# A change to a kernel

A Trainium2 kernel in raw Bass. Each change is traced through the code before it is run; then its result is given, and at the end why.

## The inputs

From the reference program:

~~~python
D_MODEL = 1024
BATCH = 1
SEQ = 512
DEPTH = 2
N_A_LAYERS = DEPTH // 2
N_B_LAYERS = DEPTH - N_A_LAYERS
D_FF = 4 * D_MODEL
NORM_EPS = 1e-6
NEG = -1e30
DIFF_HEAD_DIM = 64
DIFF_HEADS = D_MODEL // (2 * DIFF_HEAD_DIM)
Q_BLOCK = 128
REL_BUCKETS = 32
REL_MAX_DIST = 128
REL_HEADS = 2 * DIFF_HEADS
NSA_HEAD_DIM = 64
NSA_HEADS = D_MODEL // NSA_HEAD_DIM
NSA_KV_HEADS = 4
NSA_GROUP = NSA_HEADS // NSA_KV_HEADS
CMP_LEN = 32
CMP_STRIDE = 16
CMP_HIDDEN = 256
SLC_LEN = 64
SLC_TOPK = 16
SLC_FORCED_LOCAL = 2
FORCE_BONUS = 1e4
WINDOW = 512
NSA_Q_BLOCK = 32
NSA_IN_COLS = NSA_HEADS * NSA_HEAD_DIM + 3 * NSA_HEADS
KV_COLS = 6 * NSA_KV_HEADS * NSA_HEAD_DIM
DEPTH_2 = 1
D_MIX = D_MODEL
SSD_WIDTH = D_MIX // 2
SSD_HEAD_DIM = 64
SSD_HEADS = SSD_WIDTH // SSD_HEAD_DIM
SSD_GROUPS = 2
SSD_STATE = 128
SSD_CONV = 4
SSD_CHUNK = 128
ATTN_WIDTH = D_MIX // 4
ATTN_HEAD_DIM = 64
ATTN_HEADS = ATTN_WIDTH // ATTN_HEAD_DIM
ATTN_BLOCK = 128
CONV_KERNEL = 31
N_EXPERT_GROUPS = 4
def setup_inputs(seed=0):
    out = dict(first_inputs(seed))
    for name, value in second_inputs(seed + 1).items():
        if name != "x":
            out[name + "_2"] = value
    return out
def setup_inputs(seed=0):
    import zlib
    import numpy as np
    out = dict(_drawn_inputs(seed))
    spreads = {}
    factors = {'attn_norm': 4.241,
     'a_subln': 5.806,
     'kv_ada_b': 6.801,
     'kv_norm': 8.0,
     'cmp_pos': 4.323,
     'norm_mix_g_2': 5.763,
     'ssd_conv_b_2': 6.833,
     'ssd_d_2': 64.0,
     'ssd_norm_g_2': 8.0,
     'fox_f_bias_2': 48.872,
     'fox_norm_g_2': 8.0,
     'cm_conv_b_2': 8.0,
     'cm_ln_g_2': 8.0,
     'cm_ln_b_2': 8.0,
     'norm_ffn_g_2': 5.463,
     'b_router_group_2': 8.0,
     'b_router_expert_2': 8.0,
     'final_norm_g_2': 8.287}
    for name, (base, spread) in spreads.items():
        noise = np.random.default_rng([zlib.crc32(name.encode()), seed]).standard_normal(out[name].shape)
        drawn = base * np.exp(spread * noise) if base else spread * noise
        out[name] = __import__('jax').numpy.asarray(drawn.astype(out[name].dtype))
    for name, factor in factors.items():
        out[name] = (out[name] * factor).astype(out[name].dtype)
    return out
~~~

## The kernel

This version passes the check below. Parts that the changes do not touch are left out, as marked.

~~~python
import math
from contextlib import ExitStack
import numpy as np
import concourse.bass as bass
from concourse import mybir
F32 = mybir.dt.float32
I32 = mybir.dt.int32
U32 = mybir.dt.uint32
ACT = mybir.ActivationFunctionType
ALU = mybir.AluOpType
AX = mybir.AxisListType
P = 128
T = 512
NT = T // P
D = 1024
KT = D // P
# ... lines 17 to 28 left out
EXPERTS, EGROUPS, EPG = 32, 4, 8
D_EXP = 512
OVER = 11
# ... lines 32 to 41 left out
    at = 0
# ... lines 43 to 51 left out
    at = 0
# ... lines 53 to 65 left out
CON = {}
def con_plan():
    at = 0
# ... lines 69 to 72 left out
        CON[name] = (at, n)
# ... lines 74 to 77 left out
    def __init__(self, eng, sem, base=0):
        self.eng, self.sem, self.base, self.n = eng, sem, base, 0
# ... lines 80 to 92 left out
    def sem(self, name):
        s = self.stack.enter_context(self.nc.semaphore(name))
        self.sems.append(s)
        return s
# ... lines 97 to 101 left out
def fl(m, name, rows=P):
    at, n = VEC[name]
    return m.vec[0:rows, at:at + n]
def con(m, name, rows=P):
    at, n = CON[name]
    return m.con[0:rows, at:at + n]
# ... lines 108 to 132 left out
    at, n = STREAM[name]
# ... lines 134 to 138 left out
    return dve.scalar_tensor_tensor(w, w, 1.0, row, ALU.mult, ALU.mult, accum_out=out)
# ... lines 140 to 146 left out
def phase_start(nc, m):
    at, n = STREAM["ada_a"]
    with Phase(nc) as ph:
        sem = ph.sem
# ... lines 151 to 157 left out
        with nc.Block(no_gpsimd_drain=True) as block:
            @block.sync
            def _(sp):
                sp.dma_start(m.vec[:], m.d_vec).then_inc(small, 16)
                sp.dma_start(m.con[:], m.d_con).then_inc(consts, 16)
# ... lines 163 to 166 left out
            def _(act):
# ... lines 168 to 172 left out
                act.activation(crow.rearrange("p (b n) -> p b n", b=2), m.ps[:, 1:3, :], ACT.Copy).then_inc(cond_ok, 1)
                act.wait_ge(xin, 16)
                for k in range(KT):
                    act.activation(m.hT[:, k, :], m.xT[:, k, :], ACT.Square).then_inc(sqd, 1)
# ... lines 177 to 186 left out
            def _(dve):
# ... lines 188 to 208 left out
                for k in range(0, KT, 2):
                    dve.wait_ge(sqd, k + 2)
                    dve.tensor_tensor(m.hT[:, k, :], m.hT[:, k, :], m.hT[:, k + 1, :], ALU.add).then_inc(paired, 1)
# ... lines 212 to 225 left out
            def _(pe):
# ... lines 227 to 236 left out
                for k in range(0, KT, 2):
                    pe.wait_ge(paired, k // 2 + 1)
                    for j in range(NT):
                        last = pe.matmul(m.ps[:, 3 + j, 0:1], m.hT[:, k, j * P:(j + 1) * P], m.ones[:, 0:1],
# ... lines 241 to 248 left out
        sums = st
# ... lines 250 to 252 left out
def diagonal(m, dve, out, st):
    return dve.tensor_tensor(out.rearrange("p (i q) -> p i q", i=NT), con(m, "ident")[:, None, :].to_broadcast([P, NT, P]),
# ... lines 255 to 257 left out
        last = pe.matmul(out[:, i:i + 1], sq[:, i * P:(i + 1) * P], m.ones[:, 0:1], start=True, stop=True)
    return last
class Squares:
    def __init__(self, m, first):
        self.acc = m.hT[:, first + 2, :]
        self.last = m.hT[:, first + 1, :]
        self.at = lambda j: self.acc if j == 0 else m.hT[:, first + j % 2, :]
# ... lines 265 to 283 left out
def spread_rows(m, pe, out, st):
    for i in range(NT):
        ins = pe.matmul(out[:, i * P:(i + 1) * P], st[:, i:i + 1].to_broadcast([P, P]), con(m, "ident"),
                        start=True, stop=True)
    return ins
def keep_busy(m, pe, bank, n):
    for _ in range(n):
        pe.matmul(m.ps[:, bank, 0:P], con(m, "ident"), con(m, "ident"), start=True, stop=True)
def scale_rows(m, dve, outs, scaled, tiles=range(KT)):
# ... lines 293 to 296 left out
def shift_rows(act, outs, scaled, h_ok):
    for j, (shift, out) in enumerate(outs):
        for k in range(KT):
            act.wait_ge(scaled, KT * j + k + 1)
            act.activation(out[:, k, :], out[:, k, :], ACT.Identity, bias=shift[:, k:k + 1]).then_inc(h_ok, 1)
def blocks(a):
    return a.rearrange("p (i q) -> p i q", i=NT)
# ... lines 304 to 312 left out
def phase_diff(nc, m):
    at, _ = STREAM["diff"]
# ... lines 315 to 333 left out
    ident, flip = con(m, "ident"), con(m, "flip")
    rows = (3, 2, 1, 0)
    place = lambda h, i, mm: 8 * h + 2 * rows.index(i) + mm
    heads = DIFF_HEADS
    with Phase(nc) as ph:
        sem = ph.sem
        (proj, q_sb, k_sb, v_sb, score, biased, expd, inv, part, comb, tr, tr_a, tr_d, vtr, v_tok, pv, o_sb, hsq,
         hsum, mod_done, chn, hs, h_ok, var_in, rooted) = (
            sem(x) for x in ("proj", "q_sb", "k_sb", "v_sb", "score", "biased", "expd", "inv", "part", "comb", "tr", "tr_a",
                             "tr_d", "vtr", "v_tok", "pv", "o_sb", "hsq", "hsum", "mod_done",
                             "chn", "hs", "h_ok", "var_in", "rooted"))
        outs = [(m.mod0[:, 0:8], m.hT)]
# ... lines 346 to 349 left out
        with nc.Block(no_gpsimd_drain=True) as block:
# ... lines 351 to 364 left out
            def _(pe):
                def project_first():
# ... lines 367 to 369 left out
                    for k in range(KT):
                        pe.wait_ge(h_ok, k + 1)
                        for j in (0, 2, 1):
                            ins = pe.matmul(m.ps[:, 2 + j, :], w[:, k, j * P:(j + 1) * P], m.hT[:, k, :],
# ... lines 374 to 376 left out
                def project(h, j, k0, k1):
# ... lines 378 to 389 left out
                    for k in range(k0, k1):
                        last = pe.matmul(m.ps[:, 2 + j, :], w[:, k, j * P:(j + 1) * P], m.hT[:, k, :],
# ... lines 392 to 394 left out
                def v_rows(h):
                    pe.wait_ge(v_sb, h + 1)
                    pe.wait_ge(q_sb, h + 1)
                    for i in range(NT):
                        last = pe.transpose(m.ps[:, 2, i * P:(i + 1) * P], vs[:, i * P:(i + 1) * P], ident)
# ... lines 400 to 418 left out
                def finish(h):
                    pe.wait_ge(comb, 4 * h + 4)
                    for c, kts in enumerate(turned):
# ... lines 422 to 425 left out
                        for kt in kts:
                            for i in range(kt, NT):
                                last = pe.transpose(m.ps[:, landing[c], o:o + P],
                                                    ex[:, 0, off[i] + kt * P:off[i] + (kt + 1) * P], flip)
# ... lines 430 to 469 left out
            def _(act):
                def q_evac(h):
                    act.wait_ge(proj, 3 * h + 1)
                    act.activation(blocks(qs[:, h % 2, :]), blocks(m.ps[:, 2, :])[:, :, ::-1], ACT.Copy, scale=SCALE
                                   ).then_inc(q_sb, 1)
                def v_evac(h):
# ... lines 476 to 478 left out
                    act.activation(vs, m.ps[:, 4, :], ACT.Copy).then_inc(v_sb, 1)
                def vt_evac(h):
# ... lines 481 to 483 left out
                    act.activation(vt[:, h % 2, :], m.ps[:, 2, :], ACT.Copy).then_inc(v_tok, 1)
# ... lines 485 to 490 left out
                def output(h):
                    act.wait_ge(pv, h + 1)
                    act.activation(oT[:, h, :], m.ps[:, 4, :], ACT.Copy).then_inc(o_sb, 1)
# ... lines 494 to 496 left out
                shift_rows(act, outs, hs, h_ok)
# ... lines 498 to 500 left out
                for h in range(heads):
# ... lines 502 to 512 left out
                    for c in (0, 2):
# ... lines 514 to 516 left out
                        act.activation(aT[:, koff[c]:koff[c] + width[c]], m.ps[:, landing[c], 0:width[c]], ACT.Copy
# ... lines 518 to 524 left out
            def _(dve):
# ... lines 526 to 541 left out
                def first_rows(c):
# ... lines 543 to 550 left out
                    scale_rows(m, dve, outs, hs, (2 * c, 2 * c + 1))
# ... lines 552 to 560 left out
                scale_rows(m, dve, outs, hs, range(4))
# ... lines 562 to 596 left out
def phase_residual(nc, m, name, actT, gate, gains, parts=(), silu=()):
    at, n = STREAM[name]
# ... lines 599 to 601 left out
    flat_h = m.hT[:].rearrange("p k t -> p (k t)")
# ... lines 603 to 605 left out
    p1_all = m.tmp[:, 0:4 * H]
    u2, u3, u4 = (m.tmp[:, 4 * H + H * j:5 * H + H * j] for j in range(3))
    results = [m.tmp[:, 7 * H:8 * H], m.rs[:, 0:H], m.rs[:, H:2 * H]]
    b11, b12, b21, b22 = actT[:, 0:4, 0:H], actT[:, 0:4, H:T], actT[:, 4:8, 0:H], actT[:, 4:8, H:T]
    def quarters(p):
        c, q = pairs[p]
        w = m.ring[:, (at + c) % RING, :].rearrange("p (k n) -> p k n", k=8)
        lo, hi = slice(q * P, (q + 1) * P), slice(256 + q * P, 256 + (q + 1) * P)
# ... lines 614 to 622 left out
    with Phase(nc) as ph:
        sem = ph.sem
# ... lines 625 to 630 left out
        with nc.Block(no_gpsimd_drain=True) as block:
# ... lines 632 to 709 left out
            def _(act):
# ... lines 711 to 714 left out
                for h in range(2):
                    act.wait_ge(prod, order_of("P1", 2 * h + 1))
                    act.activation(p1_all[:, 2 * H * h:2 * H * (h + 1)], m.ps[:, 2 * h, :], ACT.Copy).then_inc(p1_ok, 1)
# ... lines 718 to 727 left out
            def _(dve):
# ... lines 729 to 751 left out
                def joined(j, f, h, a, b, done):
                    r = results[j % 3]
                    dve.tensor_tensor(r, a, b, ALU.add).then_inc(done, 1)
                    x = m.xT[:, f, h * H:(h + 1) * H]
                    dve.wait_ge(done, j // 4 + 1)
# ... lines 757 to 800 left out
def phase_mlp(nc, m, name1, name2, shift, gate, cvec, mod_out, mod_bias, width, gains, inner=None):
    hid = m.big[:, :].rearrange("p (f t) -> p f t", f=32)
    tiles = width // P
    crow = m.tmp[:, 0:D]
    oflat = m.oT[:].rearrange("p k t -> p (k t)")
    H = T // 2
    PRODUCTS = 7
    at, n = STREAM[name1]
    fills = name1 == "mlp1_b"
    def modulation(dve, n, j0, j1, o, done, total):
# ... lines 811 to 813 left out
        for j in range(j0, min(j1, tiles)):
            w = m.ring[:, slot, j * D:(j + 1) * D]
            dve.scalar_tensor_tensor(w, w, 1.0, crow, ALU.mult, ALU.mult, accum_out=mod_out[:, o + j:o + j + 1]).then_inc(done, 1)
        if j1 == 4:
            dve.wait_ge(done, total)
# ... lines 819 to 823 left out
    p1, u2, u3, u4 = (m.tmp[:, 1024 + H * j:1024 + H * (j + 1)] for j in range(4))
    bank = dict(P1=0, P6=1, P5=2, P7=3, P2=4, P4=5, P3=6)
    b11, b12, b21, b22 = m.hT[:, 0:4, 0:H], m.hT[:, 0:4, H:T], m.hT[:, 4:8, 0:H], m.hT[:, 4:8, H:T]
# ... lines 827 to 839 left out
    def quarters(c, q):
        w = m.ring[:, chunk1(c)[0], :].rearrange("p (k n) -> p k n", k=8)
        lo, hi = slice(q * P, (q + 1) * P), slice(256 + q * P, 256 + (q + 1) * P)
# ... lines 843 to 847 left out
    flat_h = m.hT[:].rearrange("p k t -> p (k t)")
    v1, v2, v3, v4 = oflat[:, 3072:3584], oflat[:, 3584:4096], flat_h[:, 3072:3584], flat_h[:, 3584:4096]
    cres = m.rs[:]
    factors = m.tmp[:, 1024:1040].rearrange("p (f c) -> p f c", c=2)
    either = m.tmp[:, 1040:1044].rearrange("p (f c) -> p f c", c=2)
# ... lines 853 to 864 left out
    with Phase(nc) as ph:
        sem = ph.sem
        cond_in, cond_ok, mod_done, chn, zeroed, hs, h_ok = (sem(s) for s in (
            "cond_in", "cond_ok", "mod_done", "chn", "zeroed", "hs", "h_ok"))
# ... lines 869 to 879 left out
        outs = [(shift, m.hT)]
        with nc.Block(no_gpsimd_drain=True) as block:
            @block.gpsimd
            def _(pool):
                if not fills:
                    return
                pool.memset(m.zero[:], 0.0).then_inc(zeroed, 1)
                pool.wait_ge(zeroed, 1)
# ... lines 888 to 895 left out
            def _(pe):
                def product(i, name, a, b, k0=None):
                    for k in range(4):
                        if k0 is not None:
                            pe.wait_ge(h_ok, k0 + k + 1)
                        ins = pe.matmul(place(i, name), a[:, k, :], b[:, k, :], start=(k == 0), stop=(k == 3))
                    ins.then_inc(prod, 1)
                for k in range(KT):
                    ins = pe.matmul(m.ps[:, 5 + k // 4, (k % 4) * P:(k % 4 + 1) * P], cvec[:, k:k + 1].to_broadcast([P, P]),
                                    con(m, "ident"), start=True, stop=True)
# ... lines 906 to 1024 left out
            def _(act):
# ... lines 1026 to 1030 left out
                shift_rows(act, outs, hs, h_ok)
                act.wait_ge(cond_in, 1)
                act.activation(crow.rearrange("p (b n) -> p b n", b=2), m.ps[:, 5:7, :], ACT.Copy).then_inc(cond_ok, 1)
                for i, (c, q) in enumerate(pairs):
# ... lines 1035 to 1038 left out
                    act.activation(p1, place(i, "P1"), ACT.Copy).then_inc(p1_ok, 1)
# ... lines 1040 to 1047 left out
                for half in range(2):
# ... lines 1049 to 1051 left out
                    act.activation(v1, m.ps[:, bank["P1"], :], ACT.Copy).then_inc(v1_ok, 1)
# ... lines 1053 to 1068 left out
            def _(dve):
# ... lines 1070 to 1082 left out
                scale_rows(m, dve, outs, hs)
                dve.wait_ge(hs, KT)
                dve.sem_inc(scaled_ok, 1)
                dve.wait_ge(h_ok, KT)
# ... lines 1087 to 1159 left out
                def outputs(half):
                    ps = lambda name: m.ps[:, bank[name], :]
                    done = (lambda n: PRODUCTS * 15 + n) if half == 0 else (lambda n: PRODUCTS * 30 + 2 * n)
                    f = 4 * half
                    dve.wait_ge(v1_ok, half + 1)
                    dve.wait_ge(prod2, done(2))
                    dve.tensor_tensor(v2, v1, ps("P6"), ALU.add).then_inc(v2_ok, 1)
                    dve.wait_ge(v2_ok, half + 1)
                    dve.wait_ge(prod2, done(3))
                    dve.tensor_tensor(v4, v2, ps("P5"), ALU.add).then_inc(v4_ok, 1)
                    dve.wait_ge(prod2, done(4))
# ... lines 1171 to 1175 left out
                    dve.wait_ge(prod2, done(5))
# ... lines 1177 to 1179 left out
                    dve.wait_ge(prod2, done(6))
# ... lines 1181 to 1183 left out
                    dve.wait_ge(prod2, done(7))
# ... lines 1185 to 1216 left out
                    ins = dve.scalar_tensor_tensor(g, scale, 1.0, gain, ALU.add, ALU.mult)
                    if inner is not None:
                        c2.link(ins)
                        dve.tensor_tensor(g, g, inner, ALU.mult)
                if inner is not None:
                    dve.wait_ge(summed, 4)
                    c2.link(dve.tensor_copy(m.st[:, NT:2 * NT], sums_at[:, 0, :]))
                    dve.scalar_tensor_tensor(m.st[:, 0:NT], m.st[:, NT:2 * NT], EPS, sums_at[:, 1, :], ALU.mult, ALU.add
                                             ).then_inc(whole, 1)
                dve.wait_ge(rooted, 1)
                dve.reciprocal(m.st[:, 0:NT], m.st[:, 0:NT]).then_inc(inverse, 1)
                if inner is not None:
                    dve.wait_ge(rooted, 2)
                    dve.reciprocal(m.st[:, NT:2 * NT], m.st[:, NT:2 * NT])
def phase_cmp(nc, m):
    at, _ = STREAM["cmp"]
    b = m.big
    hkv = m.hkv
    kvc = b[:, 4096:8192].rearrange("p (s g t) -> p s g t", s=2, g=NSA_G)
    rp = b[:, 8192:8192 + 3968].rearrange("p (s j g n) -> p s j g n", s=2, j=16, g=NSA_G)
    hid = b[:, 12288:12800].rearrange("p (s h g n) -> p s h g n", s=2, h=2, g=NSA_G)
# ... lines 1238 to 1245 stand in the diff
                s, gp = j // 2, j % 2
                eng.wait_ge(kv, j + 1)
                src = m.ps[64 * par:64 * par + 64, j, :]
                op(kvc[0:64, s, 2 * gp + par, :], src).then_inc(split, 1)
                op(kvc[64:128, s, 2 * gp + par, 0:T - 1], src[:, 1:T]).then_inc(split, 1)
        with nc.Block(no_gpsimd_drain=True) as block:
            @block.sync
            def _(sp):
                prefetch(m, sp, "cmp")
            @block.gpsimd
            def _(pool):
                pool.memset(b[:, 12288:12800], 0.0).then_inc(zeroed, 1)
                pool.memset(m.vbd, 0.0).then_inc(zeroed, 1)
                pool.memset(m.kcB, 0.0).then_inc(zeroed, 1)
            @block.tensor
            def _(pe):
                chunk, full, v = ring_chunk(m, at)
                pe.wait_ge(full, v)
                keep_busy(m, pe, 5, 7)
                w = chunk.rearrange("p (k n) -> p k n", k=8)
                for j in range(4):
                    for k in range(KT):
                        pe.wait_ge(h_ok, k + 1)
# ... lines 1269 to 1280 stand in the diff
                pe.wait_ge(split, 16)
                for s in range(2):
                    chunk, full, v = ring_chunk(m, at + 1 + s)
                    pe.wait_ge(full, v)
                    w = chunk.rearrange("p (j h) -> p j h", j=16)
                    for h in range(2):
                        for j in range(16):
                            pe.wait_ge(posd, 16 * s + j + 1)
# ... lines 1289 to 1298 stand in the diff
                    last = pe.matmul(m.ps[:, 5, 0:P], w2k[:, h * P:(h + 1) * P], hid[:, 0, h, :, :],
                                     start=(h == 0), stop=(h == 1))
                last.then_inc(kc, 1)
                pe.wait_ge(act1, 5)
                for g in range(NSA_G):
                    for h in range(2):
                        last = pe.matmul(m.ps[0:32, 6, g * HD:(g + 1) * HD], hid[:, 1, h, g, :],
                                         w2v[:, h * HD:(h + 1) * HD], start=(h == 0), stop=(h == 1))
                last.then_inc(vc, 1)
            @block.scalar
            def _(act):
# ... lines 1310 to 1316 stand in the diff
                    act.activation(hid[:, i // 2, i % 2, :, 0:N_CMP],
                                   m.ps[:, i, 0:124].rearrange("p (g n) -> p g n", g=NSA_G),
                                   ACT.Gelu_apprx_tanh).then_inc(act1, 1)
            @block.vector
            def _(dve):
                scale_rows(m, dve, outs, hs)
                copies(dve, dve.tensor_copy, 0)
                dve.wait_ge(split, 16)
                pos = fl(m, "cmp_pos")
                for s in range(2):
# ... lines 1327 to 1334 stand in the diff
                    dve.tensor_copy(m.kcB.rearrange("p (g n) -> p g n", g=NSA_G)[64 * h:64 * h + 64, :, 32 * h:32 * h + 32],
                                    m.ps[64 * h:64 * h + 64, 5, 0:P].rearrange("p (g n) -> p g n", g=NSA_G)).then_inc(done, 1)
                dve.wait_ge(vc, 1)
                for r in range(NSA_R):
                    dve.tensor_copy(m.vbd.rearrange("p (g n) -> p g n", g=NSA_G)[32 * r:32 * r + 32, :, r * HD:(r + 1) * HD],
                                    m.ps[0:32, 6, 0:256].rearrange("p (g n) -> p g n", g=NSA_G)).then_inc(done, 1)
def phase_nsa(nc, m):
    at, _ = STREAM["nsa"]
    b = m.big
    take = lambda o, n: b[:, o:o + n]
    hkv = m.hkv
    qs = take(4096, 2048).rearrange("p (b s t) -> p b s t", b=2, s=2)
    kb = take(6144, 2048).rearrange("p (b s t) -> p b s t", b=2, s=2)
    vt = take(8192, 1024).rearrange("p (b k n) -> p b k n", b=2, k=NT)
    pcT = take(9216, 512)
    rel = take(9728, 2048).rearrange("p (r n) -> p r n", r=NSA_R)
    vT = m.rs[:]
    slot = lambda j: m.ring[:, (at + j) % RING, 1024:1024 + 2560].rearrange("p (h n) -> p h n", h=2)
    ex = [take(11776, 2560).rearrange("p (h n) -> p h n", h=2), slot(2)]
    aT = slot(3)
    t = m.tmp
    cs = t[:, 0:512].rearrange("p (i r n) -> p i r n", i=NT, r=NSA_R)
    stats = lambda o: t[:, o:o + 16].rearrange("p (s h i) -> p s h i", s=2, h=2)
    mx, sm, rc = stats(512), stats(528), stats(544)
    cm, cw = t[:, 560:576], t[:, 576:592]
    gates = m.gates.rearrange("p (i n) -> p i n", i=NT)
    ident, flip = con(m, "ident"), con(m, "flip")
# ... lines 1362 to 1367 left out
    rows = (3, 2, 1, 0)
    place = lambda n, i, h: 8 * n + 2 * rows.index(i) + h
    bank = lambda i, h: 2 * (i % 2) + h
# ... lines 1371 to 1373 left out
    with Phase(nc) as ph:
        sem = ph.sem
# ... lines 1376 to 1382 left out
        with nc.Block(no_gpsimd_drain=True) as block:
# ... lines 1384 to 1401 left out
            def _(pe):
                def piece(g, v, k0, k1):
# ... lines 1404 to 1420 left out
                    src = m.hT if j < 2 else hkv
# ... lines 1422 to 1425 left out
                def v_rows(g):
# ... lines 1427 to 1429 left out
                    for i in range(NT):
                        last = pe.transpose(m.ps[:, 7, i * P:(i + 1) * P], vT[:, i * P:(i + 1) * P], ident)
# ... lines 1432 to 1458 left out
                def transposes(n):
# ... lines 1460 to 1465 left out
                    for c, kts in enumerate(turned):
                        for h in range(2):
# ... lines 1468 to 1472 left out
                            for kt in kts:
                                for i in range(kt, NT):
                                    last = pe.transpose(m.ps[:, landing(c, h), o:o + P],
                                                        e[:, h, off[i] + kt * P:off[i] + (kt + 1) * P], flip)
                                    o += P
                            last.then_inc(tr, 1)
                def cmp_transposes(g):
                    pe.wait_ge(cready, g + 1)
                    pe.wait_ge(turned_in[0], 3 * (4 * g + 1) + 1)
                    for i in range(NT):
                        last = pe.transpose(m.ps[:, 4, i * P:(i + 1) * P], cs[:, i, :, :].rearrange("p r n -> p (r n)"), flip)
                    last.then_inc(ctr, 1)
                def apply(n):
# ... lines 1486 to 1491 left out
                    for kt in range(NT):
                        for h in range(2):
                            if kt < 3:
                                pe.wait_ge(turned_in[h], 3 * n + kt + 1)
                            last = pe.matmul(m.ps[64 * h:64 * h + 64, 6, kt * P:T], vt[:, g % 2, kt, br * HD:(br + 1) * HD],
                                             aT[:, h, koff[kt]:koff[kt] + T - kt * P],
                                             start=(br == 0 and kt == 0), stop=False, skip_group_check=True)
                    last.then_inc(pv, 1)
                    if br == 1:
                        pe.wait_ge(pct_sb, g + 1)
                        pe.matmul(m.ps[:, 6, :], m.vbd[:, 256 * g + p2 * P:256 * g + (p2 + 1) * P], pcT, start=False, stop=True,
                                  skip_group_check=True).then_inc(omm, 1)
                for v in range(3):
                    piece(0, v, 0, KT)
                scores(0, rows[0:2])
                scores(0, rows[2:4])
                piece(0, 3, 0, KT)
                v_rows(0)
                for n in range(units):
# ... lines 1511 to 1514 left out
                    if ahead:
                        scores(n + 1, rows[0:2])
# ... lines 1517 to 1520 left out
                    if ahead:
                        scores(n + 1, rows[2:4])
# ... lines 1523 to 1529 left out
            def _(act):
                def evac(g, v):
# ... lines 1532 to 1534 left out
                    if j < 2:
                        act.activation(blocks(qs[:, g % 2, j, :]), blocks(m.ps[:, spot(g, v), :])[:, :, ::-1], ACT.Copy, scale=SCALE
                                       ).then_inc(q_sb, 1)
                    else:
                        if j == 2 and g:
                            act.wait_ge(vtr, g)
                        act.activation(vT[64 * (j - 2):64 * (j - 2) + 64, :], m.ps[64:128, spot(g, v), :], ACT.Copy).then_inc(v_sb, 1)
                def v_evac(g):
                    act.wait_ge(vtr, g + 1)
                    act.activation(vt[:, g % 2, :, :], m.ps[:, 7, :].rearrange("p (k n) -> p k n", k=NT),
                                   ACT.Copy).then_inc(v_tok, 1)
# ... lines 1546 to 1554 left out
                exps(0, rows)
                evac(0, 3)
                v_evac(0)
                for n in range(units):
# ... lines 1559 to 1562 left out
                    if ahead:
                        exps(n + 1, rows)
# ... lines 1565 to 1569 left out
                    for c in range(3):
# ... lines 1571 to 1573 left out
                        act.activation(aT[:, 0, koff[c]:koff[c] + width[c]], m.ps[:, landing(c, 0), 0:width[c]],
                                       ACT.Copy).then_inc(tr_a, 1)
                    if v == 1:
# ... lines 1577 to 1579 left out
                        act.activation(pcT, m.ps[:, 4, :], ACT.Copy).then_inc(pct_sb, 1)
                    if v % 2 == 1:
                        p2 = v // 2
                        act.wait_ge(omm, 2 * g + p2 + 1)
                        act.activation(m.oT[:, 2 * g + p2, :], m.ps[:, 6, :], ACT.Copy).then_inc(o_sb, 1)
            @block.vector
            def _(dve):
# ... lines 1587 to 1606 left out
                def scale(n):
# ... lines 1608 to 1612 left out
                    dve.tensor_tensor(rc[:, n % 2, :, :], rc[:, n % 2, :, :],
                                      gates[:, :, c:c + 4:3].rearrange("p i h -> p h i"), ALU.mult).then_inc(inv, 1)
# ... lines 1615 to 1619 left out
                def cmp_max(g):
                    dve.wait_ge(cscore, g + 1)
                    neg = con(m, "cmp_neg").rearrange("p (i o n) -> p i o n", i=NT, o=1)
# ... lines 1623 to 1628 left out
                def cmp_weights(g):
# ... lines 1630 to 1632 left out
                    ok = con(m, "cmp_ok").rearrange("p (i o n) -> p i o n", i=NT, o=1)
                    c1.link(dve.tensor_tensor(g4(cw), g4(cw), gates[:, :, 12 * g:12 * g + 12:3], ALU.mult))
# ... lines 1635 to 1639 left out
                bias(0, rows)
                for n in range(units):
                    g, v = n // 4, n % 4
                    ahead, more = n + 1 < units, g + 1 < NSA_G
                    if ahead:
                        bias(n + 1, rows[0:2])
# ... lines 1646 to 1648 left out
                    if ahead:
                        bias(n + 1, rows[2:4])
# ... lines 1651 to 1661 left out
    at = 0
# ... lines 1663 to 1670 left out
    at, n = MIX[name]
    return m.big[:, at:at + n]
def phase_mix(nc, m):
    at, _ = STREAM["mix"]
# ... lines 1675 to 1683 left out
    sg = m.tmp[:, 0:1024].rearrange("p (j t) -> p j t", j=2)
# ... lines 1685 to 1689 left out
    btok = m.tmp[:, 0:256].rearrange("p (s n) -> p s n", s=2)
    er = m.tmp[:, 512:1536].rearrange("p (s n) -> p s n", s=2)
    prev = m.tmp[:, 1536:2048].rearrange("p (g n) -> p g n", g=2)
# ... lines 1693 to 1698 left out
    sqa = [m.tmp[:, 512 * j:512 * j + 512] for j in range(3)]
    sqb = m.tmp[:, 1536:2048]
# ... lines 1701 to 1712 left out
    ident, tri = con(m, "ident"), con(m, "tri_ones")[:, 0:P]
# ... lines 1714 to 1716 left out
    rows = (3, 2, 1, 0)
    turned = ((0,), (1,), (2, 3))
    place = lambda n, i, h: 8 * n + 2 * rows.index(i) + h
# ... lines 1720 to 1724 left out
    with Phase(nc) as ph:
        sem = ph.sem
        (hs, h_ok, x_spread, vrows, dtf_in, vread, tile_in, ev_a, u_in, padded, conv, sig, ready, expd, summed, ac, decayed,
         chn) = (sem(s) for s in (
            "hs", "h_ok", "x_spread", "vrows", "dtf_in", "vread", "tile_in", "ev_a", "u_in", "padded", "conv", "sig", "ready",
# ... lines 1730 to 1737 left out
        outs = [(m.mod2[:, 0:8], m.hT)]
        def tile_bank(n):
            return n % 4 if n < 12 else (n % 2 if n < 16 else 0)
        with nc.Block(no_gpsimd_drain=True) as block:
# ... lines 1742 to 1749 left out
            def _(pe):
                def piece(n, k0, k1):
# ... lines 1752 to 1769 left out
                    for k in range(k0, k1):
                        last = pe.matmul(m.ps[:, tile_bank(n), :], w[:, k, j * P:(j + 1) * P], m.hT[:, k, :],
# ... lines 1772 to 1779 left out
                def x_rows(n):
# ... lines 1781 to 1784 left out
                    for j in range(2):
                        last = pe.transpose(m.ps[:, 4, j * P:(j + 1) * P], xbc[:, 2 * g + j, c * P:(c + 1) * P], ident)
# ... lines 1787 to 1792 left out
                def b_rows(n):
                    g, c = steps[n]
                    pe.wait_ge(xd, n + 1)
                    pe.transpose(m.ps[:, 4, 0:P], xbc[:, 4 + g, c * P:(c + 1) * P], ident).then_inc(bt, 1)
                def products(n):
                    g, c = steps[n]
                    cols = slice(c * P, (c + 1) * P)
# ... lines 1800 to 1824 left out
                def scores(n, which):
                    pe.wait_ge(ev_a, 12 + 2 * n)
                    for i in which:
                        for h in range(2):
# ... lines 1829 to 1837 left out
                            pe.matmul(m.ps[:, sbank(i, h), 0:(i + 1) * P], q[64 * h:64 * h + 64, n, i * P:(i + 1) * P],
                                      kk[64 * h:64 * h + 64, n, 0:(i + 1) * P], start=True, stop=False, skip_group_check=True)
                        for h in range(2):
                            pe.matmul(m.ps[:, sbank(i, h), i * P:(i + 1) * P], ident, con(m, "neg_future"),
                                      start=False, stop=True, skip_group_check=True).then_inc(score, 1)
                def transposes(n):
                    pe.wait_ge(scaled, 8 * n + 8)
                    for c, kts in enumerate(turned):
                        for h in range(2):
# ... lines 1847 to 1853 left out
                            for kt in kts:
                                for i in range(kt, NT):
                                    last = pe.transpose(m.ps[:, landing(c, h), o:o + P],
                                                        ex[n][:, h, off[i] + kt * P:off[i] + (kt + 1) * P], ident)
# ... lines 1858 to 1876 left out
                for i in range(NT):
                    for k in range(KT):
                        if i == 0:
                            pe.wait_ge(h_ok, k + 1)
                        last = pe.matmul(m.ps[:, 2 + i, 0:268], m.hT[:, k, i * P:(i + 1) * P], w[:, k, 0:268],
# ... lines 1882 to 1922 left out
                scores(0, rows[0:2])
# ... lines 1924 to 1930 left out
                scores(0, rows[2:4])
                piece(17, 0, KT)
                scores(1, rows[0:2])
                piece(18, 0, KT)
                scores(1, rows[2:4])
# ... lines 1936 to 1948 left out
            def _(act):
                def raw_row(j):
                    act.wait_ge(tile_in, 5 + j)
                    act.activation(raw[:, j, 3:515], m.ps[:, tile_bank(4 + j), :], ACT.Copy).then_inc(ev_a, 1)
# ... lines 1953 to 1955 left out
                def query_key(n):
                    act.wait_ge(tile_in, n + 1)
                    out = (kk if n % 2 else q)[:, (n - 12) // 2, :]
                    act.activation(out, m.ps[:, tile_bank(n), :], ACT.Copy, scale=1.0 if n % 2 else SCALE).then_inc(ev_a, 1)
                def decays(n):
# ... lines 1961 to 1971 left out
                    act.activation(btok[:, n % 2, :], m.ps[:, 4, 0:P], ACT.Copy).then_inc(btc, 1)
                def key_row(h, bank):
                    act.wait_ge(nbs, h + 1)
                    act.activation(nb[h], m.ps[:, bank, :], ACT.Copy).then_inc(nbc, 1)
# ... lines 1976 to 1980 left out
                def exps(n):
                    for i in rows:
# ... lines 1983 to 1987 left out
                def copies(n):
                    for c in range(3):
# ... lines 1990 to 1992 left out
                        act.activation(aT[0][:, koff[c]:koff[c] + width[c]], m.ps[:, landing(c, 0), 0:width[c]],
                                       ACT.Copy).then_inc(tr_a, 1)
# ... lines 1995 to 1999 left out
                shift_rows(act, outs, hs, h_ok)
# ... lines 2001 to 2005 left out
                act.activation(v[:, :, :], m.ps[:, 2:6, 0:256], ACT.Copy).then_inc(vread, 1)
                for j in range(2):
                    act.wait_ge(tile_in, 2 * j + 1)
                    act.activation(sg[:, j, :], m.ps[:, 2 * j, :], ACT.Sigmoid).then_inc(ev_a, 1)
# ... lines 2010 to 2048 left out
                act.activation(m.oT[:, 4, :], m.ps[:, 1, :], ACT.Copy).then_inc(o_sb, 1)
# ... lines 2050 to 2059 left out
                act.activation(m.oT[:, 5, :], m.ps[:, 1, :], ACT.Copy).then_inc(o_sb, 1)
# ... lines 2061 to 2063 left out
            def _(dve):
# ... lines 2065 to 2090 left out
                def masked(n):
# ... lines 2092 to 2099 left out
                    dve.tensor_tensor(hn(dm[:, n % 2, :]), hn(dm[:, n % 2, :]),
                                      con(m, "neg_upper_t")[:, None, :].to_broadcast([P, 4, P]), ALU.add).then_inc(msk, 1)
# ... lines 2102 to 2148 left out
                scale_rows(m, dve, outs, hs)
                dve.wait_ge(x_spread, 1)
                dve.wait_ge(hs, KT)
# ... lines 2152 to 2230 left out
                bias(0, rows)
# ... lines 2232 to 2236 left out
                bias(1, rows[0:2])
                z_gate(1)
                scale(0)
                bias(1, rows[2:4])
# ... lines 2241 to 2283 left out
def weight_buffers(m):
    return [m.big[:, 0:CH], m.big[:, CH:2 * CH]] + [m.ring[:, (N_STREAM + j) % RING, :] for j in range(RING)] + [
        m.oT[:].rearrange("p k t -> p (k t)"), m.hT[:].rearrange("p k t -> p (k t)"), m.big[:, 2 * CH:3 * CH]]
# ... lines 2287 to 2296 left out
def phase_route(nc, m):
    rows = m.big[:, 8192:12288].rearrange("p (i n) -> p i n", i=NT)
    s = m.tmp
    at = [0]
# ... lines 2301 to 2307 left out
    gl, el = lg3[:, :, 0:EGROUPS], lg3[:, :, EGROUPS:36]
# ... lines 2309 to 2311 left out
    both = take(NT * EXPERTS).rearrange("p (i n) -> p i n", i=NT)
# ... lines 2313 to 2315 left out
    cnt, over, start, tmp32, key, rank, base, cap, jump, less, more, at_rank = (take(EXPERTS) for _ in range(12))
# ... lines 2317 to 2330 left out
    ident = con(m, "ident")
    bc = lambda a, n: a[:, :, None].to_broadcast([P, NT, n])
    ibc = lambda a, n: a[:, None, :].to_broadcast([P, NT, n])
    with Phase(nc) as ph:
        sem = ph.sem
        tr, ev, logit, chn, eg, expd, marked, counted, base_in, prefix, slotted, ordered, hs, h_ok = (
            sem(x) for x in ("tr", "ev", "logit", "chn", "eg", "expd", "marked", "counted", "base_in", "prefix",
                             "slotted", "ordered", "hs", "h_ok"))
        picked, compared, ranked, placed, xpick, xa, zeroed = (sem(x) for x in (
# ... lines 2340 to 2342 left out
        with nc.Block(no_gpsimd_drain=True) as block:
            @block.tensor
            def _(pe):
# ... lines 2346 to 2350 left out
                for k in range(KT):
                    pe.wait_ge(h_ok, k + 1)
# ... lines 2353 to 2404 left out
            def _(act):
                shift_rows(act, outs, hs, h_ok)
                act.wait_ge(gate_in, 1)
                act.activation(gate_rows(m).rearrange("p (b n) -> p b n", b=2), m.ps[:, 4:6, :], ACT.Copy).then_inc(gate_ok, 1)
                act.wait_ge(eg, 1)
                act.activation(ge, ge, ACT.Exp).then_inc(expd, 1)
                for i in range(NT):
                    act.wait_ge(tr, i + 1)
                    act.activation(rows[:, i, :].rearrange("p (b n) -> p b n", b=2), m.ps[:, 4 + 2 * (i % 2):6 + 2 * (i % 2), :],
                                   ACT.Copy).then_inc(ev, 1)
                    act.wait_ge(ev, i + 1)
                    act.dma_start(m.d_xt[i * P:(i + 1) * P, :], rows[:, i, :]).then_inc(m.written, 16)
                act.wait_ge(eg, 2)
                act.activation(sc[:, 4, :], sc[:, 4, :], ACT.Exp).then_inc(expd, 1)
                for h in range(2):
                    act.wait_ge(xpick, h + 1)
                    act.activation(xt0[:, 512 * h:512 * h + 512], m.ps[:, 4 + h, :], ACT.Copy).then_inc(xa, 1)
            @block.vector
            def _(dve):
                c1 = Chain(dve, chn)
                dve.memset(ahead[:, 0, :], 0.0).then_inc(zeroed, 1)
# ... lines 2426 to 2431 left out
                dve.tensor_tensor(ge, gl, bc(mx, EGROUPS), ALU.subtract).then_inc(eg, 1)
# ... lines 2433 to 2453 left out
                dve.tensor_tensor(both, hot[0], hot[1], ALU.add).then_inc(marked, 1)
# ... lines 2455 to 2462 left out
                dve.wait_ge(zeroed, 1)
# ... lines 2464 to 2479 left out
                for i in range(NT):
                    dve.tensor_scalar(pick[:, i, :], con(m, "turn_of"), first[:, i:i + 1], None, ALU.is_equal).then_inc(picked, 1)
# ... lines 2482 to 2555 left out
def phase_experts(nc, m):
    b = m.big
    bufs = weight_buffers(m)
    two = lambda o, n: b[:, o:o + 2 * n].rearrange("p (s n) -> p s n", s=2)
# ... lines 2560 to 2565 left out
    ident = con(m, "ident")
    spread = m.tmp[:, 0:T]
    last = BLOCKS - 1
    yrows = [bufs[j].rearrange("p (i n) -> p i n", i=NT) for j in FREE]
    with Phase(nc) as ph:
        sem = ph.sem
# ... lines 2572 to 2580 left out
        with nc.Block(no_gpsimd_drain=True) as block:
# ... lines 2582 to 2613 left out
            def _(pe):
# ... lines 2615 to 2629 left out
                def front(t):
# ... lines 2631 to 2639 left out
                    for j, (kind, done) in enumerate((("g", g_ok), ("u", u_ok))):
                        product(kind, t, [m.ps[:, 2 + 2 * s + j, :]], xt[:, s, :], 512).then_inc(done, 1)
# ... lines 2642 to 2656 left out
                for done in (xtr, g_ok, u_ok):
                    pe.sem_inc(done, 1)
# ... lines 2659 to 2665 left out
                for h, done in enumerate((ya, yb)):
                    pe.wait_ge(done, BLOCKS)
# ... lines 2668 to 2671 left out
            def _(act):
                def x_half(t):
                    act.wait_ge(xtr, t + 1)
                    act.activation(xt[:, t % 2, 0:512], m.ps[:, 0, :], ACT.Copy).then_inc(xa, 1)
# ... lines 2676 to 2678 left out
                def hid_turned(t):
                    act.wait_ge(htr, t + 1)
                    act.activation(ht[t % 2], m.ps[:, 0, :], ACT.Copy).then_inc(ht_ok, 1)
# ... lines 2682 to 2695 left out
            def _(dve):
# ... lines 2697 to 2709 left out
                def rows_out(t):
# ... lines 2711 to 2713 left out
                    for h, done in enumerate((ya, yb)):
                        dve.wait_ge((da, dn)[h], t + 1)
                        dve.scalar_tensor_tensor(y[:, s, h * 512:(h + 1) * 512], m.ps[:, 6 + h, :],
                                                 m.wt[:, PLACES[t]:PLACES[t] + 1], gate_rows(m)[:, h * 512:(h + 1) * 512],
                                                 ALU.mult, ALU.mult).then_inc(done, 1)
# ... lines 2719 to 2754 left out
    at = CON["tri_ones"][0]
# ... lines 2756 to 2793 left out
def phase_over_blocks(nc, m):
# ... lines 2795 to 2798 left out
    ident = con(m, "ident")
    with Phase(nc) as ph:
        sem = ph.sem
# ... lines 2802 to 2806 left out
        with nc.Block(no_gpsimd_drain=True) as block:
# ... lines 2808 to 2825 left out
            def _(pe):
                for n in range(OVER):
# ... lines 2828 to 2835 left out
                    for j, done in ((0, g_ok), (1, u_ok)):
# ... lines 2837 to 2840 left out
                        ins.then_inc(done, 1)
# ... lines 2842 to 2853 left out
                    for h, done in enumerate((ya, yb)):
                        pe.wait_ge(done, n + 1)
# ... lines 2856 to 2859 left out
            def _(act):
                for n in range(OVER):
                    act.wait_ge(xtr, n + 1)
                    act.activation(xt[:, 0:512], m.ps[:, 0, :], ACT.Copy).then_inc(xa, 1)
# ... lines 2864 to 2866 left out
                    act.activation(ht[:, :], m.ps[:, 0, :], ACT.Copy).then_inc(ht_ok, 1)
                tail.squares(act, joined, 2 * NT * (OVER - 1))
            @block.vector
            def _(dve):
                for n in range(OVER):
# ... lines 2872 to 2884 left out
                    for h, done in enumerate((ya, yb)):
                        dve.scalar_tensor_tensor(y[:, h * 512:(h + 1) * 512], m.ps[:, 6 + h, :], m.wt[:, place:place + 1],
                                                 gate_rows(m)[:, h * 512:(h + 1) * 512], ALU.mult, ALU.mult).then_inc(done, 1)
# ... lines 2888 to 2896 left out
def phase_overflow(nc, m):
    blocks = nc.values_load(m.bexp[0:1, OVER:OVER + 1], min_val=0, max_val=OVER)
# ... lines 2899 to 2921 left out
        m.hT = sb("hT", [P, KT, T])
        m.ring = sb("ring", [P, RING, CH])
        m.big = sb("big", [P, 16384])
        m.tmp = sb("tmp", [P, 2048])
        m.rs = sb("rs", [P, T])
        m.vec = sb("vec", [P, N_VEC])
        m.con = sb("con", [P, N_CON])
# ... lines 2929 to 2963 left out
        m.gates = m.big[:, 16384 - 384:16384 - 192]
        m.ps = ctx.enter_context(nc.psum_tensor("ps", [P, 8, 512], F32))
# ... lines 2966 to 3016 left out
def arrays_of(I):
    I = {k: np.asarray(v) for k, v in I.items()}
# ... lines 3019 to 3051 left out
        at, n = VEC[name]
# ... lines 3053 to 3079 left out
    rows = lambda w: w.reshape(8, P, -1).transpose(1, 0, 2).reshape(P, -1)
# ... lines 3081 to 3089 left out
        at, n = CON[name]
# ... lines 3091 to 3102 left out
    half = BUCKETS // 2
# ... lines 3104 to 3122 left out
    row = 64 * (q // 64) + 8 * ((q % 64 + q // 64) % 8) + (q // 2 + q % 64 // 16 + 4 * (q // 64)) % 8
# ... lines 3124 to 3144 left out
~~~

## The check

Each version is built for the chip and then run in the instruction-level simulator with its race detector on. The run must end, and the outputs must be finite and agree with the reference within bounds. A version can fail by a data race, a semaphore race, a deadlock, NaN or inf, wrong values, a read of memory that it has not written, or a refusal by the build. The simulator fills memory that was never written with NaN and refuses most reads of bytes that still belong to an earlier tile.

## Change 1, to the kernel above

~~~diff
--- before.py
+++ after.py
@@ -1238,8 +1238,8 @@
     hkv = m.hkv
     with Phase(nc) as ph:
         sem = ph.sem
-        kv, split, posd, fc, zeroed, act1, kc, vc, gl, done, hs, h_ok = (sem(s) for s in (
-            "kv", "split", "posd", "fc", "zeroed", "act1", "kc", "vc", "gl", "done", "hs", "h_ok"))
+        kv, split, posd, fc, zeroed, act1, kc, vc, gl, logits, done, hs, h_ok = (sem(s) for s in (
+            "kv", "split", "posd", "fc", "zeroed", "act1", "kc", "vc", "gl", "logits", "done", "hs", "h_ok"))
         outs = [(m.mod1[:, 48:56], hkv), (m.mod1[:, 0:8], m.hT)]
         def copies(eng, op, par):
             for j in range(4):
@@ -1269,12 +1269,21 @@
                         last = pe.matmul(m.ps[:, j, :], w[:, k, j * P:(j + 1) * P], hkv[:, k, :],
                                          start=(k == 0), stop=(k == KT - 1))
                     last.then_inc(kv, 1)
+                def gate_rows_out():
+                    pe.wait_ge(logits, 2)
+                    for i in range(NT):
+                        for half in range(2):
+                            rows = slice(64 * half, 64 * half + 48)
+                            ins = pe.matmul(m.ps[:, 7, i * 48:(i + 1) * 48], m.tmp[rows, i * P:(i + 1) * P],
+                                            m.con[rows, CON["ident"][0] + 64 * half:CON["ident"][0] + 64 * half + 48],
+                                            start=(half == 0), stop=(half == 1))
+                    ins.then_inc(gl, 1)
                 wg = fl(m, "w_gates").rearrange("p (k n) -> p k n", k=8)
                 pe.wait_ge(h_ok, 2 * KT)
-                for i in range(NT):
-                    for k in range(KT):
-                        last = pe.matmul(m.ps[:, 4, i * 48:(i + 1) * 48], m.hT[:, k, i * P:(i + 1) * P], wg[:, k, :],
-                                         start=(k == 0), stop=(k == KT - 1))
+                for k in range(0, KT, 2):
+                    for half in range(2):
+                        last = pe.matmul(m.ps[64 * half:64 * half + 48, 4, :], wg[:, k + half, :], m.hT[:, k + half, :],
+                                         start=(k == 0), stop=(k == KT - 2), skip_group_check=True)
                 last.then_inc(gl, 1)
                 pe.wait_ge(kv, 4)
                 pe.sem_inc(m.free[at % RING], 1)
@@ -1289,10 +1298,10 @@
                             last = pe.matmul(m.ps[:, 2 * s + h, 0:124], w[:, j, h * P:(h + 1) * P], rp[:, s, j, :, :],
                                              start=(j == 0), stop=(j == 15))
                         last.then_inc(fc, 1)
+                        if s == 0 and h == 0:
+                            gate_rows_out()
                     pe.wait_ge(fc, 2 * s + 2)
                     pe.sem_inc(m.free[(at + 1 + s) % RING], 1)
-                pe.wait_ge(act1, 1)
-                pe.matmul(m.ps[:, 7, 0:192], con(m, "flip"), m.tmp[:, 0:192], start=True, stop=True).then_inc(gl, 1)
                 pe.wait_ge(act1, 3)
                 w2k, w2v = fl(m, "cmp_w2k"), fl(m, "cmp_w2v")
                 for h in range(2):
@@ -1310,7 +1319,11 @@
                 shift_rows(act, outs, hs, h_ok)
                 copies(act, lambda o, i: act.activation(o, i, ACT.Copy), 1)
                 act.wait_ge(gl, 1)
-                act.activation(m.tmp[:, 0:192], m.ps[:, 4, 0:192], ACT.Sigmoid).then_inc(act1, 1)
+                for half in range(2):
+                    rows = slice(64 * half, 64 * half + 48)
+                    act.activation(blocks(m.tmp[rows, 0:T]), blocks(m.ps[rows, 4, :])[:, :, ::-1], ACT.Copy).then_inc(logits, 1)
+                act.wait_ge(gl, 2)
+                act.activation(m.gates, m.ps[:, 7, 0:192], ACT.Sigmoid).then_inc(act1, 1)
                 act.wait_ge(zeroed, 1)
                 for i in range(4):
                     act.wait_ge(fc, i + 1)
@@ -1327,8 +1340,6 @@
                     for j in range(16):
                         dve.tensor_scalar(rp[:, s, j, :, :], kvc[:, s, :, 2 * j:2 * j + 481:16],
                                           pos[:, 16 * s + j:16 * s + j + 1], None, ALU.add).then_inc(posd, 1)
-                dve.wait_ge(gl, 2)
-                dve.tensor_copy(m.gates, m.ps[:, 7, 0:192]).then_inc(done, 1)
                 dve.wait_ge(kc, 1)
                 dve.wait_ge(zeroed, 3)
                 for h in range(2):
~~~

### Trace

1. The diff, hunk by hunk.
 - Hunk 1 adds semaphore `logits`; the tuple and the name string both gain it between `gl` and `done`.
 - Hunk 2 (PE) adds `gate_rows_out`: waits `logits` 2, then 8 matmuls into bank 7, columns 0:192, from `m.tmp` and `m.con`, with `gl` +1. It replaces 32 logit matmuls with 8, into bank 4, partitions 0:48 and 64:112, 512 columns.
 - Hunk 3 (PE) calls `gate_rows_out()` after the s=0, h=0 products and removes `pe.wait_ge(act1, 1)` and the flip matmul.
 - Hunk 4 (ACT) adds two reversed copies from bank 4 to `m.tmp[rows, 0:T]` with `logits` +1 each, then a wait on `gl` 2 and a sigmoid of bank 7 straight into `m.gates`.
 - Hunk 5 (DVE) removes the wait on `gl` 2 and the copy into `m.gates`, with its `done` increment.

2. Hunk 1: 12 names become 13 on both sides, in the same order. The binding is sound. One more semaphore is small against the 256 on the core, of which some are reserved, although the total cannot be formed from the printed lines.

3. Are the logit values right? Trip k=0: half 0 multiplies `wg[:, 0, :]` (128 x 48) by `m.hT[:, 0, :]` (128 x 512) into partitions 0:48; half 1 uses tile 1 into 64:112. Middle trip k=4 uses tiles 4 and 5, the last trip k=6 uses 6 and 7. All eight tiles appear once, evens below and odds above. Each output is 512 fp32, which is one bank.

4. Could the second `start` spoil the first group? Half 0 names 48 partitions from 0, hence quadrants 0 and 1; half 1 names quadrants 2 and 3. The Trainium skill's PSUM page states that the bits are cleared per bank and written quadrant. The groups are therefore independent. Both matmuls contract over all 128 rows, so they differ in column tile only, and the same page allows different column tiles in one bank at once. Bank 4 is sound for PE.

5. Are the inputs ready? `pe.wait_ge(h_ok, 2 * KT)` stands before the loop, and `outs` lists `hkv` first and `m.hT` second, so 16 covers all of `m.hT`. `last.then_inc(gl, 1)` is on k=6, half 1. Matmuls complete in program order, so `gl` 1 covers both partition halves.

6. ACT copies: source `blocks(m.ps[rows, 4, :])[:, :, ::-1]` is 48 x 4 x 128, destination the same shape in SBUF. Start partitions are 0 and 64 on both sides. ScalarE may read PSUM, and `q_evac` uses the same reversed form. The result is `tmp[r, 128 i + q] = logit[r, 128 i + 127 - q]`. No other printed instruction of the phase writes `m.tmp`. `logits` reaches 2 after both copies, which PE waits for.

7. Does the reversal agree with the removed flip? Block i as `lhsT` is 48 x 128 and the right side is a 48 x 48 identity: half 1 takes con rows 64:112 and ident columns 64:112, the diagonal there. Out[p, c] is the sum of the even and odd partial logits for token 127 - p of block i. That is what flip delivered, and sigmoid is now applied after the full sum. The arithmetic matches. The unwritten `tmp` rows 48:64 and 112:128 are not read.

8. Any deadlock? PE reaches `gate_rows_out` after `split` 16 and `posd` 1 to 16. ACT issues its `split` copies before waiting on `gl` 1, and `gl` 1 was sent earlier by PE. ACT then gives `logits` 2, PE gives `gl` 2, ACT continues to `fc`. DVE needs neither. No cycle.

9. Counts after the removals: sigmoid still makes `act1` 1, the four Gelu activations bring it to 5, and the waits on 3 and 5 keep their meaning. The removed `act1` 1 wait guarded the `m.tmp` read, now guarded by `logits` 2. `done` loses one increment; no printed line of this phase waits on it. `m.gates` is columns 16000:16192 of `m.big`, away from 4096:12800, and has one writer now. No line of this phase is left out of the print, so no hidden DVE line sits there.

10. Bank 7 between engines: ACT reads it only after `gl` 2, on the last matmul, i=3, half 1. No printed line of this phase writes it afterwards. Bank 0, written just before the call, was released by `split` 16. These orders hold.

11. Bank 7 within PE remains. Half 0 reads rows 0:48 of both operands, so it occupies array rows of the lower 64; half 1 reads rows 64:112, the upper 64. These are different row tiles, and both write `m.ps[:, 7, i * 48:(i + 1) * 48]`, all 128 partitions and the same columns. Does anything keep them apart? Only queue order: there is no wait between half 0 and half 1, nor between i=0, half 1 and i=1, half 0.

12. Is queue order enough? The Trainium skill's TensorE page says that matmuls in distinct row groups run concurrently, starting about 4 ns apart, while still completing in order. Its PSUM page says that different row tiles may not access one bank at the same time, that software must separate them, and that such writes raise `PSUM_COLLISION` at 4 or more fp32 columns. Here there are 48 columns. In-order completion does not close this, since the accesses overlap in time.

13. Does the kernel elsewhere rely on such a pair? `phase_nsa` has `bank = lambda i, h: 2 * (i % 2) + h`, and in `phase_mix` the 64-row operands `q[64 * h:64 * h + 64, ...]` go to `sbank(i, h)`, whose definition is left out. The `apply` matmuls share bank 6 but contract over all 128 rows. The printed code shows no sure example of two row tiles in one bank. In the new code the first pair, i=0, already collides, and half 1 also accumulates onto half 0's result.

14. Weighing: values, counts, operand legality and cross-engine orders all close. The open fault is the unordered pair of row tiles in bank 7, present on every schedule because the stream is fixed. The doubt is whether the detector models concurrency between row tiles of one engine; if it does not, the numbers come out right and the version passes. The forecast is a PSUM bank conflict, reported as a race, at the first two matmuls of `gate_rows_out`.

Verdict before the run: it fails with a data race (chance of passing: 36 in 100).

### Result

The version failed with a data race.

~~~text
PsumBankConflict: PSUM bank conflict (core 0): PE WRITE(ps) and the earlier PE WRITE(ps) both use PSUM bank 7, partitions 0-31, and nothing orders them: the earlier instruction is PE instruction #1626 and engine PE is only synchronized with PE instructions through #1609. PSUM collision: two Tensor Engine matmuls from different row tiles (stationary operands at SBUF partitions 0 and 64, tiling mode 64x128) write the same PSUM bank quadrant (partitions 0-127 and 0-127) without ordering. The PE array runs different row tiles of one tiling mode concurrently; on trn2 this is NRT error 1004 (PSUM_COLLISION) at 4 or more fp32 columns per matmul and silently wrong sums at 1-2 columns.
Prior Instruction I-5297 :  PE Matmult wait:S[logits]>=2 out=[dt.float32@ps_set+3584:[[4096, 128], [1, 48]]] in=[dt.float32@con_set:[[2336, 48], [1, 48]], dt.float32@tmp_set:[[2048, 48], [1, 128]]] start_tensor_calc=True stop_tensor_calc=False tile_size=(64, 128) tile_position=(0, 0) 
Current Instruction I-5298 :  PE Matmult out=[dt.float32@ps_set+3584:[[4096, 128], [1, 48]]] in=[dt.float32@con_set+149568:[[2336, 48], [1, 48]], dt.float32@tmp_set+131072:[[2048, 48], [1, 128]]] start_tensor_calc=False stop_tensor_calc=True tile_size=(64, 128) tile_position=(64, 0) 
~~~

## Trying a fix

Steps 11 and 12 found this. Instructions I-5297 and I-5298 are `i` 0, halves 0 and 1: row tiles at partitions 0 and 64, both in bank 7. Every neighbouring pair through `i` 3 alternates likewise, so each matmul needs a wait on its predecessor.

~~~diff
--- before.py
+++ after.py
@@ -1271,12 +1271,12 @@
                     last.then_inc(kv, 1)
                 def gate_rows_out():
-                    pe.wait_ge(logits, 2)
                     for i in range(NT):
                         for half in range(2):
+                            pe.wait_ge(logits, 2 + 2 * i + half)
                             rows = slice(64 * half, 64 * half + 48)
                             ins = pe.matmul(m.ps[:, 7, i * 48:(i + 1) * 48], m.tmp[rows, i * P:(i + 1) * P],
                                             m.con[rows, CON["ident"][0] + 64 * half:CON["ident"][0] + 64 * half + 48],
                                             start=(half == 0), stop=(half == 1))
-                    ins.then_inc(gl, 1)
+                            ins.then_inc(logits if 2 * i + half < 2 * NT - 1 else gl, 1)
                 wg = fl(m, "w_gates").rearrange("p (k n) -> p k n", k=8)
                 pe.wait_ge(h_ok, 2 * KT)
~~~

The first matmul still waits for both ACT copies at `logits` 2. The next seven wait for 3 to 9, each supplied by the preceding matmul's completion, so no two row tiles overlap. The eighth raises `gl` to 2, as before. The increments are all ordered after the earlier waits, and no accumulation flag changes. The remaining risk is a later fault that the bank conflict hid, such as one in the gate values. Chance of passing: 88 in 100.

The patched version passed the check.

The run confirms that ordering the eight bank 7 matmuls closes the fault and that the check finds no further one, though the patched version was not run on a chip. It is a cure, and it gives up the overlap of the two row tiles. The try's "each matmul needs a wait on its predecessor" is false of the first, which follows no other row tile in bank 7.

## Why change 1 failed

Queue order starts and ends matmuls in order, but it does not keep different row tiles from writing one bank quadrant at the same time. That rule comes from the error text and the PSUM page, and software must supply the order. Before the change, one flip matmul over all 128 rows made the whole of bank 7's output, so there was no second row tile. A chip would be harmed: error 1004 is measured at 4 or more fp32 columns, and 48 are written.

The trace in hindsight. Steps 11 and 12 decided it. The recount of `gl`, `act1`, `posd` and the `m.gates` columns agrees. Step 13 met left-out lines (`sbank` and the `phase_nsa` scores) and rightly drew nothing from them. The result settles step 14's doubt: the detector does model concurrent row tiles of one engine. The patched version keeps the logit matmuls on partitions 0:48 and 64:112 of bank 4 and passes, which agrees with step 4 in the simulator.

To carry over. When partial-row matmuls write one PSUM bank, whether or not they accumulate or share columns, check the operands' start partitions. Different row tiles of one tiling mode writing the same bank quadrant need an explicit order, because queue order does not separate them.
